# A change to a kernel

A Trainium2 kernel in Tile. Each change is traced through the code before it is run; then its result is given, and at the end why.

## The inputs

From the reference program:

~~~python
D_MODEL = 1024
BATCH = 1
SEQ = 512
DEPTH = 1
HEAD_DIM = 64
A_Q_HEADS = 8
A_KV_HEADS = 2
A_WINDOW = 128
B_GROUPS = ((128, 1), (512, 4), (2048, 16))
B_HEADS_PER_GROUP = 8
A_WIDTH = A_Q_HEADS * HEAD_DIM
B_WIDTH = B_HEADS_PER_GROUP * HEAD_DIM
N_BRANCHES = 2
N_BUCKETS = 32
MAX_DISTANCE = 1024
REL_HEADS = A_Q_HEADS + len(B_GROUPS) * B_HEADS_PER_GROUP
PROJ_SIZES = (A_WIDTH, A_KV_HEADS * HEAD_DIM, A_KV_HEADS * HEAD_DIM,
              len(B_GROUPS) * B_WIDTH, len(B_GROUPS) * B_WIDTH, len(B_GROUPS) * B_WIDTH,
              A_WIDTH, B_WIDTH, N_BRANCHES * D_MODEL)
IN_WIDTH = sum(PROJ_SIZES)
EPS = 1e-6
NEG_INF = -1e30
DEPTH_2 = 2
D_MIX = D_MODEL
A_HEADS = 4
A_WIDTH_2 = A_HEADS * HEAD_DIM
A_CHUNK = 128
B_HEADS = 8
B_DK = 64
B_DV = 64
B_WIDTH_2 = B_HEADS * B_DV
B_CONV = 4
B_CHUNK = 64
C_HEADS = 4
C_DK = 32
C_DV = 64
C_KEY = C_HEADS * C_DK
C_WIDTH = C_HEADS * C_DV
C_RANK = 16
C_TAU = 16.0
C_CHUNK = 64
D_FF = 2816
EPS_2 = 1e-5
def setup_inputs(seed=0):
    out = dict(first_inputs(seed))
    for name, value in second_inputs(seed + 1).items():
        if name != "x":
            out[name + "_2"] = value
    return out
def setup_inputs(seed=0):
    import zlib
    import numpy as np
    out = dict(_drawn_inputs(seed))
    spreads = {}
    factors = {'norm_gain': 8.0,
     'q_norm_a': 8.0,
     'k_norm_a': 8.0,
     'q_norm_b': 8.0,
     'k_norm_b': 8.0,
     'sink_a': 8.0,
     'b_merge': 8.0,
     'sgu_ln_g_2': 8.0,
     'sgu_ln_b_2': 58.326,
     'sgu_b_2': 3.52,
     'gdn_norm_g_2': 2.719,
     'gla_gate_up_2': 3.661,
     'gla_gate_b_2': 8.0,
     'gla_norm_g_2': 5.053}
    for name, (base, spread) in spreads.items():
        noise = np.random.default_rng([zlib.crc32(name.encode()), seed]).standard_normal(out[name].shape)
        drawn = base * np.exp(spread * noise) if base else spread * noise
        out[name] = jnp.asarray(drawn.astype(out[name].dtype))
    for name, factor in factors.items():
        out[name] = (out[name] * factor).astype(out[name].dtype)
    return out
~~~

## The kernel

This version passes the check below. Parts that the changes do not touch are left out, as marked.

~~~python
import math
from contextlib import ExitStack
import numpy as np
import concourse.bass as bass
import concourse.tile as tile
from concourse import mybir
from concourse.masks import make_identity
from concourse._compat import with_exitstack
F32 = mybir.dt.float32
F32R = mybir.dt.float32r
BF16 = mybir.dt.bfloat16
I32 = mybir.dt.int32
AF = mybir.ActivationFunctionType
ALU = mybir.AluOpType
AX = mybir.AxisListType
PSUM = bass.MemoryType.PSUM
DRAM = bass.MemoryType.DRAM
T = 512
D = 1024
NT = 4
NEG = -1e30
ALPHA = (2.0 * 2) ** 0.25
BIAS_SPECS = (
    (384, -128, 1, 128, 1),
    (256, -64, 1, 64, 1),
    (128, 0, 4, 64, 1),
    (128, 0, 4, 127, 4),
)
def _t5_bucket(rel):
    half, max_exact = 16, 8
    ret = (rel > 0).astype(np.int64) * half
    n = np.abs(rel)
    nf = np.maximum(n, max_exact).astype(np.float32)
    large = max_exact + (np.log(nf / np.float32(max_exact)) / np.float32(math.log(1024 / max_exact))
                         * np.float32(half - max_exact)).astype(np.int32)
    large = np.minimum(large, half - 1)
    return ret + np.where(n < max_exact, n, large)
def _onehot():
    oh = np.zeros((64, 4, 512), np.float32)
    for g, (w, off, stride, lim, mult) in enumerate(BIAS_SPECS):
        for i in range(w + 127):
            rel = (w - 1 - i) + off
            if abs(rel) <= lim and rel % mult == 0:
                oh[int(_t5_bucket(np.array(rel * stride))), g, i] = 1.0
            else:
                oh[32, g, i] = 1.0
    return oh
def _pairsel():
    e = np.zeros((128, 4, 128), np.float32)
    for p in range(4):
        for j in range(2):
            e[2 * p + j, p, j * 64:(j + 1) * 64] = 1.0
    return e
def _masks():
    m = np.arange(128)[:, None]
    i = np.arange(128)[None, :]
    same = (m // 64) == (i // 64)
    out = np.zeros((128, 6, 128), np.float32)
    out[:, 0] = same & (m <= i)
    out[:, 1] = m < 64
    out[:, 2] = m >= 64
    out[:, 3] = m <= i
    out[:, 4] = same & (m > i)
    out[:, 5, 0:64] = (m % 64) <= np.arange(64)[None, :]
    out[:, 5, 64] = (m[:, 0] // 16) % 2 == 0
    out[:, 5, 65] = (m[:, 0] // 16) % 2 == 1
    for b in range(4):
        out[:, 5, 68 + b] = (m[:, 0] // 16) % 4 == b
    out[:, 5, 66] = m[:, 0] < 64
    out[:, 5, 67] = m[:, 0] >= 64
    out[:, 5, 80:96] = (m % 16) == np.arange(16)[None, :]
    return out
def _blockdiag():
    return (np.arange(128)[:, None] // 32 == np.arange(256)[None, :] // 64).astype(np.float32)
def _gather():
    g = np.zeros((128, 15, 128), np.float32)
    for m in range(15):
        for j in range(128):
            g[16 * (j // 16) + m, m, j] = 1.0
    return g
CONSTS = {"c_onehot": _onehot(), "c_pairsel": _pairsel(), "c_masks": _masks(), "c_blockdiag": _blockdiag(),
          "c_gather": _gather()}
def build(ctx, tc, A, out, stage="all"):
    nc = tc.nc
    V, S, G, PE = nc.vector, nc.scalar, nc.gpsimd, nc.tensor
    const = ctx.enter_context(tc.tile_pool(name="const", bufs=1))
    xpool = ctx.enter_context(tc.tile_pool(name="xT", bufs=1))
    ident = const.tile([128, 128], F32, name="ident")
    make_identity(nc, ident)
    mhalf = const.tile([128, 16], F32, name="mhalf")
    nwt = const.tile([128, 4, 2, 16], F32, name="nwt")
    G.memset(mhalf, -0.5)
    xTh = xpool.tile([128, 8, T], F32R, name="xTh")
    xTl = xpool.tile([128, 8, T], F32R, name="xTl")
    uid = [0]
    def weights(es, nst, nw, side="left"):
        return pool(es, nm("w"), side), nst, nw
    def nm(s):
        uid[0] += 1
        return f"{s}{uid[0]}"
    def pool(es, name, side="left"):
        return es.enter_context(tc.tile_pool(name=name, bufs=1, side=side, reuse_waits="tile"))
    def mm(o, a, b, start=True, stop=True):
        PE.matmul(o, a, b, start=start, stop=stop)
    B = {}
    def banks(es, **n):
        B.clear()
        for name, bufs in n.items():
            B[name] = es.enter_context(tc.tile_pool(name=nm("ps" + name), bufs=bufs, space=PSUM, reuse_waits="tile"))
    def bank(name):
        return B[name].tile([128, 512], F32, tag="bank", name=nm(name))
    def mmbank():
        return bank("mm")
    def mxbank():
        return bank("mx")
    def bcast(t, n, total_shape=None):
        return t.unsqueeze(len(t.shape)).to_broadcast(list(t.shape) + [n])
    def rows(src):
        n = src.shape[-1]
        return bass.AP(tensor=src.tensor, offset=src.offset, ap=[[0, 128], [1, n]])
    def powhalf(o, i, mul, add, pool=False, pin=False):
        n = o.shape[-1]
        if n == 1 or pool:
            keep = tc.keep_in_program_order if pin else lambda ins: ins
            keep(G.tensor_scalar(out=o, in0=i, scalar1=mul, scalar2=add, op0=ALU.mult, op1=ALU.add))
            keep(G.tensor_tensor(out=o, in0=o, in1=mhalf[:, 0:n], op=ALU.pow))
            return
        uid[0] += 1
        x, t = (nwt[:, uid[0] % 4, j, 0:n] for j in range(2))
        V.tensor_scalar(out=x, in0=i, scalar1=mul, scalar2=add, op0=ALU.mult, op1=ALU.add)
        V.tensor_scalar(out=o.bitcast(I32), in0=x.bitcast(I32), scalar1=-0.5, scalar2=1597463007.0, op0=ALU.mult, op1=ALU.add)
        for _ in range(3):
            V.tensor_mul(t, o, o)
            V.scalar_tensor_tensor(out=t, in0=t, scalar=-0.5, in1=x, op0=ALU.mult, op1=ALU.mult)
            V.scalar_tensor_tensor(out=o, in0=t, scalar=1.5, in1=o, op0=ALU.add, op1=ALU.mult)
    def split(hi, lo, src, eng=None):
        S.activation(hi, src, AF.Copy)
        V.tensor_sub(lo, src, hi.bitcast(F32))
    class Piece:
        def __init__(self, src, k0, nk, c0, ncol, w=None):
            wp, nst, nw = w or WP
            self.hk = nk // 2
            self.parts = []
            for h in range(2):
                r = (k0 + h * self.hk) * 128
                st = wp.tile([128, self.hk, ncol], F32, tag="wst", name=nm("wst"), bufs=nst)
                nc.sync.dma_start(st, src[r:r + self.hk * 128, c0:c0 + ncol].rearrange("(k p) c -> p k c", p=128))
                hi = wp.tile([128, self.hk, ncol], F32R, tag="wh", name=nm("wh"), bufs=nw)
                lo = wp.tile([128, self.hk, ncol], F32R, tag="wl", name=nm("wl"), bufs=nw)
                split(hi, lo, st)
                self.parts.append((hi, lo))
        def at(self, k):
            hi, lo = self.parts[k // self.hk]
            return hi[:, k % self.hk, :], lo[:, k % self.hk, :]
    WP = weights(ctx, 2, 4)
    later = []
    def flush():
        todo = later[:]
        later.clear()
        for f in todo:
            f()
    def mm3(o, ah, al, bh, bl, start, stop):
        mm(o, al, bh, start, False)
        mm(o, ah, bl, False, False)
        mm(o, ah, bh, False, stop)
    def ws_block(src, c0, nm_, sink, nk=8, xh=None, xl=None):
        xh = xTh if xh is None else xh
        xl = xTl if xl is None else xl
        for m in range(0, nm_, 2):
            g = min(2, nm_ - m)
            pc = Piece(src, 0, nk, c0 + m * 128, g * 128)
            ps = [mmbank() for _ in range(g)]
            for kh in range(0, nk, pc.hk):
                for j in range(g):
                    for k in range(kh, kh + pc.hk):
                        wh, wl = pc.at(k)
                        mm3(ps[j], wh[:, j * 128:(j + 1) * 128], wl[:, j * 128:(j + 1) * 128],
                            xh[:, k, :], xl[:, k, :], k == 0, k == nk - 1)
            flush()
            for j in range(g):
                sink(m + j, ps[j])
    def as_pieces(src, c0, ncol, nk=8):
        per = 4 if ncol > 256 else 8
        return [Piece(src, k1, min(per, nk - k1), c0, ncol) for k1 in range(0, nk, per)]
    def as_block(src, c0, ncol, sink, tok, nk=8, xh=None, xl=None, pcs=None):
        xh = xTh if xh is None else xh
        xl = xTl if xl is None else xl
        per = 4 if ncol > 256 else 8
        pcs = pcs or as_pieces(src, c0, ncol, nk)
        hk = pcs[0].hk
        for t0 in range(0, NT, 2):
            ps = [mmbank() for _ in range(2)]
            for kh in range(0, nk, hk):
                for j in range(2):
                    for k in range(kh, kh + hk):
                        wh, wl = pcs[k // per].at(k % per)
                        mm3(ps[j][:, 0:ncol], xh[:, k, tok(t0 + j)], xl[:, k, tok(t0 + j)], wh, wl, k == 0, k == nk - 1)
            flush()
            for j in range(2):
                sink(t0 + j, ps[j][:, 0:ncol])
    def nat(t):
        return slice(t * 128, (t + 1) * 128)
    def perm(t):
        return slice(t, T, 4)
    def to_T(src, t):
        for h in range(2):
            half_T(src, t, h)
    def half_T(src, t, h):
        ps = mxbank()
        for j in range(4):
            PE.transpose(ps[:, j * 128:(j + 1) * 128], src[:, (4 * h + j) * 128:(4 * h + j + 1) * 128], ident)
        pv = ps.rearrange("p (k c) -> p k c", k=4)
        split(xTh[:, 4 * h:4 * h + 4, nat(t)], xTl[:, 4 * h:4 * h + 4, nat(t)], pv)
    def open_xr(side):
        A["xres"] = ExitStack()
        A["xr"] = pool(A["xres"], nm("xr"), side).tile([128, NT, D], F32, name=nm("xr"))
    def block1(ahead):
        w_in = A["w_in"][0]
        es0 = ExitStack()
        op = pool(es0, "b1o")
        esw = ExitStack()
        banks(esw, mm=3, mx=4, oa=1)
        dp = ctx.enter_context(tc.tile_pool(name="b1d", bufs=1, space=DRAM))
        esb = ExitStack()
        bp = pool(esb, "b1b", "right")
        oh = bp.tile([64, 4, 512], F32, name="oh")
        e32 = bp.tile([128, 4, 128], F32, name="e32")
        with tc.tile_pool(name="b1n", bufs=4, side="right", reuse_waits="tile") as np_:
            gb = np_.tile([128, D], F32, tag="gb", name="gb", bufs=1)
            nc.scalar.dma_start(gb, rows(A["norm_gain"][0]))
            def load(t):
                xt = np_.tile([128, D], F32, tag="xt", name=nm("xt"))
                nc.sync.dma_start(xt, A["x"][0, nat(t), :])
                return xt
            def normed(t, xt):
                hn = np_.tile([128, D], F32, tag="hn", name=nm("hn"))
                ss = np_.tile([128, 1], F32, tag="ss", name=nm("ss"))
                S.activation(hn, xt, AF.Square, accum_out=ss)
                rs = np_.tile([128, 1], F32, tag="rs", name=nm("rs"))
                powhalf(rs, ss, 1.0 / D, 1e-6, pin=True)
                for h in range(2):
                    hc = slice(h * 512, (h + 1) * 512)
                    V.scalar_tensor_tensor(out=hn[:, hc], in0=xt[:, hc], scalar=rs, in1=gb[:, hc], op0=ALU.mult, op1=ALU.mult)
                    half_T(hn, t, h)
            xs = [load(t) for t in range(2)]
            normed(0, xs[0])
            normed(1, xs[1])
            first = as_pieces(w_in, 0, 512)
            xs += [load(t) for t in range(2, 4)]
            normed(2, xs[2])
            normed(3, xs[3])
        gq = {}
        for br in "ab":
            g = op.tile([128, 2], F32, name=f"gqk{br}")
            for j, nme in enumerate(("q_norm_", "k_norm_")):
                for h in range(2):
                    nc.sync.dma_start(g[h * 64:(h + 1) * 64, j:j + 1], A[nme + br][0].unsqueeze(1))
            o = op.tile([128, 1], F32, name=f"gq{br}")
            G.tensor_tensor(out=o, in0=g[:, 0:1], in1=g[:, 1:2], op=ALU.mult)
            G.tensor_scalar(out=o, in0=o, scalar1=0.125, scalar2=None, op0=ALU.mult)
            gq[br] = o
        sinkb = op.tile([128, 8], F32, name="sinkb")
        nc.sync.dma_start(sinkb, rows(A["sink_a"][0]))
        scr = dp.tile([4, 8, 512], F32, name="scr")
        nc.scalar.dma_start(oh, A["c_onehot"])
        rb = bp.tile([64, 32], F32, name="rb")
        V.memset(rb[32:64], NEG)
        nc.scalar.dma_start(rb[0:32], A["rel_bias"])
        for g in range(4):
            ps = mxbank()
            mm(ps[0:8, :], rb[:, 8 * g:8 * g + 8], oh[:, g, :])
            vt = bp.tile([8, 512], F32, tag="vt", name=nm("vt"), bufs=2)
            S.activation(vt, ps[0:8, :], AF.Copy)
            nc.scalar.dma_start(scr[g], vt)
        psel = op.tile([128, 4, 128], F32R, name="psel")
        nc.scalar.dma_start(e32, A["c_pairsel"])
        S.activation(psel, e32, AF.Copy)
        esb.close()
        oT = [op.tile([128, 4, T], F32, name=f"oT{g}") for g in range(4)]
        mst = [op.tile([128, 4, 8], F32, name=f"mst{g}") for g in range(4)]
        dst = [op.tile([128, 4, 8], F32, name=f"dst{g}") for g in range(4)]
        es1 = ExitStack()
        ap = pool(es1, "b1a")
        kbd = ap.tile([128, 4, 2, T], F32, name="kbd")
        for p in range(4):
            G.memset(kbd[64:128, p, 0, :], 0.0)
            G.memset(kbd[0:64, p, 1, :], 0.0)
        qT = ap.tile([128, 4, T], F32, name="qT")
        def headnorm(ps, nh, outs=None):
            w = nh * 64
            qn = ap.tile([128, 512], F32, tag="qn", name=nm("qn"), bufs=4)
            S.activation(qn[:, 0:w], ps, AF.Copy)
            sq = ap.tile([128, 512], F32, tag="sq", name=nm("sq"), bufs=1)
            S.activation(sq[:, 0:w], qn[:, 0:w], AF.Square)
            ss = ap.tile([128, 8], F32, tag="ss", name=nm("ss"), bufs=3)
            V.tensor_reduce(out=ss[:, 0:nh], in_=sq[:, 0:w].rearrange("p (h d) -> p h d", h=nh), axis=AX.X, op=ALU.add)
            rs = ap.tile([128, 8], F32, tag="rs", name=nm("rs"), bufs=3)
            powhalf(rs[:, 0:nh], ss[:, 0:nh], 1.0 / 64, 1e-6)
            qv = qn[:, 0:w].rearrange("p (h d) -> p h d", h=nh)
            for o in outs or (qv,):
                V.tensor_tensor(out=o, in0=qv, in1=bcast(rs[:, 0:nh], 64), op=ALU.mult)
            return qn
        def group(g):
            br = "a" if g == 0 else "b"
            tok = perm if g >= 2 else nat
            W, off = BIAS_SPECS[g][0:2]
            npair = 1 if g == 0 else 4
            c_q = 0 if g == 0 else 768 + (g - 1) * 512
            c_k = 512 if g == 0 else 2304 + (g - 1) * 512
            c_v = 640 if g == 0 else 3840 + (g - 1) * 512
            bias = ap.tile([128, 8, W], F32, tag="bias", name=nm("bias"), bufs=1)
            nc.scalar.dma_start(bias, bass.AP(tensor=scr.tensor, offset=scr.offset + g * 8 * 512,
                                              ap=[[1, 128], [512, 8], [1, W]]))
            def put_q(t, ps):
                qn = headnorm(ps, 8)
                def post():
                    tp = mxbank()
                    for p in range(4):
                        PE.transpose(tp[:, p * 128:(p + 1) * 128], qn[:, p * 128:(p + 1) * 128], ident)
                    S.activation(qT[:, :, nat(t)], tp.rearrange("a (p c) -> a p c", p=4), AF.Copy, scale=gq[br])
                later.append(post)
            v = {}
            def put_k(t, ps):
                qn = headnorm(ps, 8)
                def post():
                    tp = mxbank()
                    for p in range(4):
                        PE.transpose(tp[:, p * 128:(p + 1) * 128], qn[:, p * 128:(p + 1) * 128], ident)
                    tv = tp.rearrange("a (p c) -> a p c", p=4)
                    S.activation(kbd[0:64, :, 0, nat(t)], tv[0:64], AF.Copy)
                    V.tensor_copy(kbd[64:128, :, 1, nat(t)], tv[64:128])
                later.append(post)
            def put_v(t, ps):
                v[t] = ap.tile([128, 512], F32, tag="v", name=nm("v"), bufs=7)
                S.activation(v[t][:, 0:ps.shape[-1]], ps, AF.Copy)
            def put_kva(t, ps):
                kd = ap.tile([128, 2, 2, 64], F32, tag="kd", name=nm("kd"), bufs=2)
                headnorm(ps[:, 0:128], 2, [kd[:, :, j, :] for j in range(2)])
                def post():
                    tp = mxbank()
                    for k in range(2):
                        PE.transpose(tp[:, k * 128:(k + 1) * 128], kd[:, k].rearrange("p j d -> p (j d)"), ident)
                    tv = tp[:, 0:256].rearrange("a (p c) -> a p c", p=2)
                    S.activation(kbd[0:64, 0:2, 0, nat(t)], tv[0:64], AF.Copy)
                    V.tensor_copy(kbd[64:128, 0:2, 1, nat(t)], tv[64:128])
                later.append(post)
                put_v(t, ps[:, 128:256])
            as_block(w_in, c_q, 512, put_q, tok, pcs=first if g == 0 else None)
            if g == 0:
                as_block(w_in, c_k, 256, put_kva, tok)
            else:
                as_block(w_in, c_k, 512, put_k, tok)
                as_block(w_in, c_v, 512, put_v, tok)
            flush()
            if g == 1:
                vsh = []
                for s in range(5):
                    vs = ap.tile([128, 512], F32, tag="v", name=nm("vsh"), bufs=7)
                    if s == 0:
                        G.memset(vs[0:64], 0.0)
                    else:
                        nc.scalar.dma_start(vs[0:64], v[s - 1][64:128])
                    if s == 4:
                        G.memset(vs[64:128], 0.0)
                    else:
                        nc.scalar.dma_start(vs[64:128], v[s][0:64])
                    vsh.append(vs)
            nchunk = W // 128
            def span(t):
                if g >= 2:
                    return 0, 128, t * 128
                k0 = t * 128 + off
                return max(0, -k0), min(W, T - k0), k0
            nmx, es, ets, oacc = {}, {}, {}, {}
            def scores(t, p):
                lo, hi, k0 = span(t)
                w = hi - lo
                if p == 0:
                    nmx[t] = ap.tile([128, 8], F32, tag="nmx", name=nm("nmx"), bufs=3)
                e = es[t, p] = ap.tile([128, 2, W], F32, tag="e", name=nm("e"), bufs=4)
                if g == 1 and w < W:
                    cut = (0, 64) if t == 0 else (192, 256)
                    G.memset(e[:, :, cut[0]:cut[1]], 0.0)
                kp = p // 2 if g == 0 else p
                if W == 384:
                    sv = []
                    for j in range(2):
                        sp = mxbank()
                        mm(sp[:, 0:w], qT[:, p, nat(t)], kbd[:, kp, j, k0 + lo:k0 + hi])
                        sv.append(sp[:, 0:w])
                else:
                    sp = mxbank()
                    mm(sp[:, 0:2 * w].rearrange("a (j c) -> a j c", j=2), qT[:, p, nat(t)],
                       kbd[:, kp, :, k0 + lo:k0 + hi])
                    sv = [sp[:, j * w:(j + 1) * w] for j in range(2)]
                h0 = 2 * p
                for j in range(2):
                    h = h0 + j
                    V.tensor_tensor_reduce(
                        out=e[:, j, lo:hi], in0=sv[j], in1=bias[:, h, W - hi:W - lo][:, ::-1], scale=1.0,
                        scalar=sinkb[:, h:h + 1] if g == 0 else -3e38, op0=ALU.add, op1=ALU.max,
                        accum_out=mst[g][:, t, h:h + 1])
                G.tensor_scalar(out=nmx[t][:, h0:h0 + 2], in0=mst[g][:, t, h0:h0 + 2], scalar1=-1.0, scalar2=None,
                                op0=ALU.mult)
                for j in range(2):
                    h = h0 + j
                    S.activation(e[:, j, lo:hi], e[:, j, lo:hi], AF.Exp, bias=nmx[t][:, h:h + 1],
                                 accum_out=dst[g][:, t, h:h + 1])
            def chunks(t):
                lo, hi, _ = span(t)
                return (lo // 128, -(-hi // 128)) if g == 0 else (0, nchunk)
            def turn(t, p):
                c_lo, c_hi = chunks(t)
                nch = c_hi - c_lo
                e = es[t, p]
                eTs = ets[t, p] = ap.tile([128, 2, 3, 128], F32, tag="eT", name=nm("eT"), bufs=3)
                if nch <= 2:
                    tp = mxbank()
                    for j in range(2):
                        for c in range(nch):
                            PE.transpose(tp[:, (j * nch + c) * 128:(j * nch + c + 1) * 128],
                                         e[:, j, (c_lo + c) * 128:(c_lo + c + 1) * 128], ident)
                    V.tensor_copy(eTs[:, :, 0:nch, :],
                                  tp[:, 0:2 * nch * 128].rearrange("a (j c q) -> a j c q", j=2, c=nch))
# ... lines 425 to 453 left out
        m1, d1 = (op.tile([128, 4, 8], F32, name=n) for n in ("m1", "d1"))
        for g in range(4):
            group(g)
            if g == 1:
                md = dp.tile([2, T, 8], F32, name="md")
                for i, (src, dst_) in enumerate(((mst[1], m1), (dst[1], d1))):
                    nc.scalar.dma_start(md[i].rearrange("(t p) h -> p t h", p=128), src)
                    nc.scalar.dma_start(dst_, md[i].rearrange("(p t) h -> p t h", t=4))
        gates = {}
        for br, c0 in (("a", 5376), ("b", 5888)):
            gates[br] = op.tile([128, 4, T], F32, name=f"gate{br}")
            def put_gate(p, ps, br=br):
                S.activation(gates[br][:, p, :], ps, AF.Copy)
            ws_block(w_in, c0, 4, put_gate)
        es1.close()
        es2 = ExitStack()
        yp = pool(es2, "b1y", "right")
        es3 = ExitStack()
        cp = pool(es3, "b1c")
        chl = {}
        def headrows(src, g):
            ps = mxbank()
            for t in range(NT):
                PE.transpose(ps[0:8, nat(t)], src[:, t, :], ident)
            ch = cp.tile([128, T], F32R, name=f"ch{g}")
            cl = cp.tile([128, T], F32R, name=f"cl{g}")
            G.memset(ch.bitcast(F32), 0.0)
            G.memset(cl.bitcast(F32), 0.0)
            split(ch[0:8], cl[0:8], ps[0:8, :])
            chl[g] = (ch, cl)
        ea = cp.tile([128, 4, 8], F32, name="ea")
        V.tensor_tensor(out=ea, in0=sinkb.unsqueeze(1).to_broadcast([128, 4, 8]), in1=mst[0], op=ALU.subtract)
        S.activation(ea, ea, AF.Exp)
        V.tensor_add(ea, ea, dst[0])
# ... lines 488 to 490 left out
        mx = cp.tile([128, 4, 8], F32, name="mxall")
        V.tensor_max(mx, mg_[1], mg_[2])
        V.tensor_max(mx, mx, mg_[3])
        den = cp.tile([128, 4, 8], F32, name="den")
# ... lines 495 to 504 left out
        bm = yp.tile([128, 16], F32, name="bm")
# ... lines 506 to 508 left out
        for br in "ab":
            yh[br] = yp.tile([128, 4, T], F32R, name=f"yh{br}")
            yl[br] = yp.tile([128, 4, T], F32R, name=f"yl{br}")
            gt = gates[br].rearrange("p k c -> p (k c)")
            S.activation(gt, gt, AF.Silu)
        def gate(br, groups):
            for p in range(4):
                y = cp.tile([128, T], F32, tag="y", name=nm("y"), bufs=3)
                for i, g in enumerate(groups):
                    cb = mxbank()
                    mm(cb, psel[:, p, :], chl[g][0], True, False)
                    mm(cb, psel[:, p, :], chl[g][1], False, True)
                    if g == 0:
                        V.tensor_mul(y, oT[g][:, p, :], cb)
                    else:
                        o = y if i == 0 else cp.tile([128, T], F32, tag="y2", name=nm("y2"), bufs=3)
# ... lines 525 to 527 left out
                        if i > 0:
                            G.tensor_tensor(out=y, in0=y, in1=o, op=ALU.add)
                G.tensor_tensor(out=y, in0=y, in1=gates[br][:, p, :], op=ALU.mult)
                split(yh[br][:, p, :], yl[br][:, p, :], y)
        gate("a", (0,))
        gate("b", (1, 2, 3))
        es3.close()
        es0.close()
        open_xr("left")
        mp = pool(es3, "b1m")
        mh = mp.tile([128, 8, T], F32R, name="mh")
        ml = mp.tile([128, 8, T], F32R, name="ml")
        sgm = {}
        def merge_gates(mg):
            for b in range(2):
                def sink(m, ps, b=b):
                    i = b * 8 + mg + m
                    s = sgm[i] = yp.tile([128, T], F32, tag="sgm", name=nm("sgm"), bufs=8)
                    S.activation(s, ps, AF.Sigmoid, bias=bm[:, i:i + 1])
                ws_block(w_in, 6400 + b * 1024 + mg * 128, 2, sink)
        def merge(mg):
            def sink_a(m, ps):
                V.tensor_mul(sgm[mg + m], sgm[mg + m], ps)
            def sink_b(m, ps):
                a, b = sgm[mg + m], sgm[8 + mg + m]
                V.tensor_mul(b, b, ps)
                G.tensor_tensor(out=a, in0=a, in1=b, op=ALU.add)
                split(mh[:, mg + m, :], ml[:, mg + m, :], a)
            ws_block(A["w_branch_a"][0], mg * 128, 2, sink_a, nk=4, xh=yh["a"], xl=yl["a"])
            ws_block(A["w_branch_b"][0], mg * 128, 2, sink_b, nk=4, xh=yh["b"], xl=yl["b"])
# ... lines 558 to 568 left out
            def sink(t, ps, h=h):
                xs = xr[:, t, h * 512:(h + 1) * 512]
                V.tensor_add(xs, xs, ps)
                def post():
                    half_T(xr[:, t, :], t, h)
                    S.activation(xs, xs, AF.Copy, scale=2 * ALPHA)
                later.append(post)
# ... lines 576 to 580 left out
    def lnorm(t, po, scale, g, b, pl, done):
        xs = A["xr"][:, t, :]
        st = pl.tile([128, 4], F32, tag="lnst", name=nm("lnst"), bufs=2)
# ... lines 584 to 589 left out
        xn = pl.tile([128, D], F32, tag="lnx", name=nm("lnx"), bufs=1)
        sq = pl.tile([128, D], BF16, tag="lnq", name=nm("lnq"), bufs=1)
# ... lines 592 to 598 left out
    def put_out(t, h):
        hc = slice(h * 512, (h + 1) * 512)
        nc.sync.dma_start(out[0, nat(t), hc], A["xr"][:, t, hc])
    def ln_rows(pl, names, l):
        o = []
        for n in names:
            r = pl.tile([128, D], F32, name=nm("lnr"))
            nc.scalar.dma_start(r, rows(A[n][l]))
            o.append(r)
        return o
    def next_tile(t, scale):
        to_T(A["xr"][:, t, :], t)
        S.activation(A["xr"][:, t, :], A["xr"][:, t, :], AF.Copy, scale=scale)
    def open_ffn(l, f, pre=None):
        es, w = pre[0:2] if pre else (ExitStack(), None)
        w = w or weights(es, 3, 5, "right")
        return es, w, [Piece(A[f"{f}_{n}_2"][l], 0, 8, 0, 256, wp) for n, wp in (("w1", w), ("w3", WP if pre else w))], []
    def hidden_tiles(pl, bufs):
        return tuple(pl.tile([128, 2, T], F32R, tag=n, name=nm(n), bufs=bufs) for n in ("hh", "hl"))
    def prod(o, pc, j, n0, n1):
        for k in range(8):
            wh, wl = pc.at(k)
            mm3(o, wh[:, j * 128:(j + 1) * 128], wl[:, j * 128:(j + 1) * 128], xTh[:, k, n0:n1],
                xTl[:, k, n0:n1], k == 0, k == 7)
    def act(sa, pa, pb, oh, ol):
        S.activation(sa, pa, AF.Silu)
        V.tensor_mul(sa, sa, pb)
        split(oh, ol, sa)
    def hidden_half(pl, pre, n0, bufs):
        if not pre[3]:
            pre[3].extend(hidden_tiles(pl, bufs))
        hh, hl = pre[3]
        ab = [mmbank().rearrange("p (j n) -> p j n", j=2) for _ in range(2)]
        for i in range(2):
            for j in range(2):
                prod(ab[i][:, j, :], pre[2][i], j, n0, n0 + 256)
        sa = pl.tile([128, T], F32, tag="sa", name=nm("sa"), bufs=min(bufs, 2)).rearrange("p (j n) -> p j n", j=2)
        act(sa, ab[0], ab[1], hh[:, :, n0:n0 + 256], hl[:, :, n0:n0 + 256])
    def ffn(l, f, ln, pre, ahead=None, scale=None):
        w1, w3, w2 = (A[f"{f}_{w}_2"][l] for w in ("w1", "w3", "w2"))
        xr = A["xr"]
        es, wf = pre[0:2]
        nxt = None
        esf = ExitStack()
        banks(esf, mm=3, mx=5)
        fp = pool(esf, nm("ffn"), "right")
        g, b = ln_rows(fp, (ln + "_g_2", ln + "_b_2"), l)
        def hidden(c):
# ... lines 647 to 652 left out
            for j in range(2):
                ab = [mmbank() for _ in range(2)]
                for i in range(2):
                    prod(ab[i], pcs[i], j, 0, T)
                act(fp.tile([128, T], F32, tag="sa", name=nm("sa"), bufs=2), ab[0], ab[1], hh[:, j, :], hl[:, j, :])
            return hh, hl
# ... lines 659 to 683 left out
        esf.close()
        if not nxt or nxt[0] is not es:
            es.close()
        return nxt
    def hview(ap_, h):
        return ap_.rearrange("p (h d) -> p h d", h=h)
    def mixer(l, pre, ahead=None, scale=None):
# ... lines 691 to 695 left out
        dp = es0.enter_context(tc.tile_pool(name=nm("mixd"), bufs=1, space=DRAM))
        od = dp.tile([T, 2, 256], F32, name=nm("od"))
        xd = dp.tile([T, D], F32, name=nm("xd"))
        yd = dp.tile([T, D], F32, name=nm("yd"))
# ... lines 700 to 702 left out
        M = pool(es0, nm("mix"))
        mk = M.tile([128, 2, 128], F32, name=nm("mk"))
# ... lines 705 to 707 left out
        def gates_(n):
            return M.tile([128, NT, 8], F32, name=nm(n))
# ... lines 710 to 712 left out
        C = pool(esc, nm("mixc"), "right")
        es1 = ExitStack()
        P1 = pool(es1, nm("mixa"))
        mk1 = P1.tile([128, 4, 128], F32, name=nm("mk"))
        nc.scalar.dma_start(mk1, A["c_masks"][:, 0:4])
        tri, ch0, ch1, triu = (mk1[:, i] for i in range(4))
        aa = P1.tile([128, NT, 512], F32, name=nm("aa"))
        def flat(a):
            return a.rearrange("p t c -> p (t c)")
        def softplus_neg(o, z):
            V.scalar_tensor_tensor(out=o, in0=z, scalar=-1.0, in1=z, op0=ALU.mult, op1=ALU.min)
            S.activation(o, o, AF.Exp)
            S.activation(o, o, AF.Ln, bias=1.0)
        cw48 = C.tile([48, 128], F32, name=nm("cw48"))
# ... lines 727 to 729 left out
        cw = C.tile([128, 4, 12], F32, name=nm("cw"))
        S.activation(cw.rearrange("p k c -> p (k c)"), ps[:, 0:48], AF.Copy)
        msc = P1.tile([128, NT, 800], F32, name=nm("msc"))
        def put0(t, ps):
            S.activation(msc[:, t, 0:512], ps, AF.Copy)
        def put1(t, ps):
            S.activation(msc[:, t, 512:800], ps, AF.Copy)
        as_block(w, 2560, 512, put0, nat, pcs=pre)
        as_block(w, 3072, 288, put1, nat)
        dtb = P1.tile([128, 2, 8], F32, name=nm("dtb"))
# ... lines 740 to 745 left out
        gup = P1.tile([16, 128], F32, name=nm("gup"))
        nc.scalar.dma_start(gup, A["gla_gate_up_2"][l])
        gbr = P1.tile([128, 128], F32, name=nm("gbr"))
        nc.scalar.dma_start(gbr, rows(A["gla_gate_b_2"][l]))
        gng = P1.tile([128, 64], F32, name=nm("gng"))
        nc.scalar.dma_start(gng, rows(A["gla_norm_g_2"][l]))
        bd = P1.tile([128, 256], F32, name=nm("bd"))
        nc.scalar.dma_start(bd, A["c_blockdiag"])
        qb = P1.tile([128, NT, 4, 128], F32, name=nm("qb"))
# ... lines 755 to 757 left out
        def g1(n, *shape):
            return P1.tile([128, *shape], F32, name=nm("gl" + n))
        def g2(n, *shape, bufs=2):
            return P1.tile([128, *shape], F32, tag=f"gl{n}", name=nm("gl" + n), bufs=bufs)
# ... lines 762 to 764 left out
        glT = P1.tile([16, T], F32, name=nm("glT"))
# ... lines 766 to 776 left out
        V.scalar_tensor_tensor(out=flat(la), in0=flat(zl), scalar=0.0, in1=flat(la), op0=ALU.min, op1=ALU.subtract)
        eb, ei, es = zl, g1("ei", NT, 128), g1("es", NT, 128)
        gtc = g1("gtc", NT, 2)
        ps = bank("fl")
# ... lines 781 to 784 left out
        mm(ps, suf, flat(la))
        S.activation(flat(es), ps, AF.Exp, scale=1.0 / 16)
        ps = bank("fl")
        for t in range(NT):
# ... lines 789 to 800 left out
        G.tensor_scalar(out=flat(egq), in0=flat(eg), scalar1=0.125, scalar2=None, op0=ALU.mult)
        for o, f in ((ekl, low), (ekh, high)):
            G.tensor_scalar(out=flat(o), in0=flat(ekd), scalar1=f, scalar2=None, op0=ALU.mult)
        gtv = gts.rearrange("q t (a p) -> q t a p", a=2)
        for a, cm in enumerate((ch0, ch1)):
            ps = bank("fl")
            mm(ps[:, 0:32], cm, flat(lg))
# ... lines 808 to 811 left out
        V.tensor_mul(ei, ei, ck)
        V.tensor_mul(es, es, ck)
        kdm = g1("kdm", NT, 2, 128)
        for a, f in enumerate((low, high)):
            G.tensor_scalar(out=kdm[:, :, a], in0=es, scalar1=f, scalar2=None, op0=ALU.mult)
        qdT, kiT = g1("qdT", T), la
        for src, dst_ in ((eb, qdT), (ei, flat(kiT))):
# ... lines 819 to 857 left out
        G.tensor_tensor(out=cr.rearrange("p t (h d) -> p t h d", h=4), in0=cr.rearrange("p t (h d) -> p t h d", h=4),
                        in1=gng.unsqueeze(1).unsqueeze(1).to_broadcast([128, NT, 4, 64]), op=ALU.mult)
# ... lines 860 to 867 left out
        ws = P1.tile([128, 4, 128], F32, name=nm("ws"))
# ... lines 869 to 874 left out
        sb4 = P1.tile([4, 128], F32, name=nm("sb4"))
# ... lines 876 to 878 left out
        sbT = P1.tile([128, 4], F32, name=nm("sbT"))
        S.activation(sbT, ps[:, 0:4], AF.Copy)
        lgr = P1.tile([128, 2, 256], F32, name=nm("lgr"))
        nc.scalar.dma_start(lgr[:, 0, :], rows(A["sgu_ln_g_2"][l]))
        nc.scalar.dma_start(lgr[:, 1, :], rows(A["sgu_ln_b_2"][l]))
        def put_a(t, ps):
            S.activation(aa[:, t], ps, AF.Copy)
# ... lines 886 to 888 left out
        mv = P1.tile([128, NT, 2], F32, name=nm("amv"))
        rs = P1.tile([128, NT], F32, name=nm("ars"))
# ... lines 891 to 904 left out
        nc.scalar.dma_start(od[:, 0, :].rearrange("(t p) c -> p t c", p=128), au)
        es1.close()
        gng2 = M.tile([128, 1], F32, name=nm("gng2"))
        for j in range(2):
# ... lines 909 to 911 left out
        def put_qkv(kind, p, ps):
            if kind == 3:
                if p % 2 == 0:
                    zs[p // 2] = (M if p else C).tile([128, 2, T], F32, name=nm("zs"))
# ... lines 916 to 918 left out
            y = C.tile([128, T], F32, tag="cy", name=nm("cy"), bufs=3)
# ... lines 920 to 925 left out
            def post():
                tp = bank("fl")
                for t in range(NT):
                    PE.transpose(tp[:, nat(t)], y[:, nat(t)], ident)
                vk[p] = C.tile([128, NT, 2, 2, 64], F32, tag="vk", name=nm("vk"), bufs=3)
                V.tensor_tensor(out=vk[p][:, :, :, 0, :], in0=tp.rearrange("a (t j d) -> a t j d", t=NT, j=2),
                                in1=beta[:, :, 2 * p:2 * p + 2].unsqueeze(3).to_broadcast([128, NT, 2, 64]), op=ALU.mult)
# ... lines 933 to 940 left out
            def norms():
                ss = C.tile([128, 16], F32, tag="css", name=nm("css"), bufs=2)
                tvs = []
                for i, (p, y) in enumerate(two):
# ... lines 945 to 947 left out
                    o = (qtok if kind == 0 else ktok)[p] = C.tile([128, NT, 2, 64], F32, tag="tk", name=nm("tk"), bufs=4)
# ... lines 949 to 951 left out
                powhalf(ss, ss, 1.0, 1e-6)
                for i, (o, tv) in enumerate(tvs):
                    sv = ss[:, 8 * i:8 * i + 8].rearrange("a (t j) -> a t j", j=2)
                    V.tensor_tensor(out=o, in0=tv, in1=sv.unsqueeze(3).to_broadcast([128, NT, 2, 64]), op=ALU.mult)
            later.append(norms)
        es3 = ExitStack()
        P3 = pool(es3, nm("mixs"))
        es2 = ExitStack()
        P2 = pool(es2, nm("mixb"))
        gth = P2.tile([128, 15, 128], F32R, name=nm("gth"))
        mvz = P2.tile([128, NT, 2, 2, 2, 64], F32, name=nm("mvz"))
        for t in range(NT):
            G.memset(mvz[:, t], 0.0)
        y64s = [P2.tile([128, 8, 128], F32, name=nm("y64")) for _ in range(2)]
        ssts = [[P3.tile([128, 128], F32, name=nm("sst")) for _ in range(2)] for _ in range(2)]
        us = [P3.tile([128, NT, 128], F32, name=nm("u")) for _ in range(2)]
# ... lines 968 to 970 left out
        def t2(n):
            return P2.tile([128, NT, 2, 64], F32, tag="t2", name=nm(n), bufs=7)
        def sm(n, wd):
            return P2.tile([128, 8, wd], F32, tag=f"sm{wd}", name=nm(n), bufs=16 if wd == 32 else 6)
        def t3(n, tag, shape, bufs=2):
            return P3.tile(shape, F32, tag=tag, name=nm(n), bufs=bufs)
        def units(a):
            return a.rearrange("p t j d -> p (t j d)")
        wT, qT, ub, kd, PT = {}, {}, {}, {}, {}
        both = []
        def heads(p):
# ... lines 982 to 986 left out
            def perhead(a):
                return a[:, :, hs].unsqueeze(3).to_broadcast(c64)
            def overhead(a):
                return a.unsqueeze(1).unsqueeze(1).to_broadcast(c64)
            lgm = t2("lgm")
            E = PT[p] = t3("PT", "PT", [128, NT, 2, 64], 4)
# ... lines 993 to 1028 left out
            if p % 2 == 0:
                both[:] = [P2.tile([128, 16, 16], dt, tag=n, name=nm(n), bufs=1) for n, dt in
# ... lines 1031 to 1052 left out
            for m0 in range(0, 15, 2):
                ms = range(m0, min(15, m0 + 2))
                if p % 2 == 1:
                    gps = bank("gd").rearrange("a (m h s) -> a m h s", m=2, h=16)
                    for m in ms:
                        for i, part in enumerate((mch, mcl)):
                            mm(gps[:, m - m0], gth[:, m, :], part, i == 0, i == 1)
                yield 1
# ... lines 1061 to 1128 left out
        def scan(p):
# ... lines 1130 to 1132 left out
            for n in range(8):
# ... lines 1134 to 1146 left out
                else:
                    mm(ps[r, 0:128], wT[p][:, tk], so)
                    V.tensor_tensor(out=u[r, t], in0=ubt, in1=ps[r, 0:128], op=ALU.subtract)
                    mm(po[r, c0:c0 + 128], qT[p][:, tk], so, first, False)
                yield 1
                if n < 7:
# ... lines 1153 to 1167 left out
        def outputs(b, h):
# ... lines 1169 to 1172 left out
            V.tensor_reduce(out=ss, in_=o.rearrange("a t j d -> a (t j) d"), axis=AX.X, op=ALU.add)
            powhalf(ss, ss, 1.0 / 64, 1e-5, True)
            def scaled():
                V.tensor_tensor(out=o.rearrange("a t j d -> a (t j) d"), in0=po.rearrange("a (u d) -> a u d", d=64),
                                in1=bcast(ss, 64), op=ALU.mult)
                later.append(turned)
            def turned():
                tp = bank("fl")
                for i in range(4):
                    PE.transpose(tp[:, nat(i)], o[:, i].rearrange("a j d -> a (j d)"), ident)
                hc = slice(h * 256, h * 256 + 256)
                z = zs[b][:, :, hc]
                V.scalar_tensor_tensor(out=z, in0=tp.rearrange("a (w c) -> a w c", w=2), scalar=gng2, in1=z,
                                       op0=ALU.mult, op1=ALU.mult)
                ks = slice(2 + 2 * b, 4 + 2 * b)
                split(xTh[:, ks, hc], xTl[:, ks, hc], z)
            later.append(scaled)
        def weave(*gens, fill=None, every=1):
            gens, n = list(gens), 0
            while gens:
# ... lines 1193 to 1195 left out
                n += 1
                if fill is not None and n % every == 0:
                    next(fill, 0)
                if n % 3 == 2:
                    flush()
            for _ in fill or ():
                pass
            flush()
        def qkvz(kinds, m0, m1):
            for kind in kinds:
                ws_block(w, (512, 1024, 1536, 2048)[kind] + m0 * 128, m1 - m0,
                         lambda m, ps, kind=kind: put_qkv(kind, m0 + m, ps))
        wo = A["w_out_2"][l]
        def wout(ks, pcs, t, h, po, start=True, stop=True):
            hc = slice(h * 512, (h + 1) * 512)
            for k in ks:
                wh, wl = pcs[k - k % 2].at(k % 2)
                mm3(po, xTh[:, k, nat(t)], xTl[:, k, nat(t)], wh[:, hc], wl[:, hc], start and k == ks[0], stop and k == ks[-1])
            return po
        def pieces(ks):
            return {k: Piece(wo, k, 2, 0, 1024) for k in ks[::2]}
        held = dict.fromkeys(((0, 0), (0, 1), (1, 0)))
        pcs = {}
        def ac():
            for t in range(NT):
                oa = C.tile([128, 4, 128], F32, tag="cy", name=nm("oa"), bufs=3)
# ... lines 1222 to 1230 left out
            for t in range(NT):
                for h in range(2):
# ... lines 1233 to 1236 left out
                    ya = C.tile([128, 512], F32, tag="cy", name=nm("ya"), bufs=3)
# ... lines 1238 to 1242 left out
        for m in range(0, 15, 4):
            n = min(4, 15 - m)
            gs = C.tile([128, 4, 128], F32, tag="cy", name=nm("gs"), bufs=3)
# ... lines 1246 to 1250 left out
        def fills():
            for p in range(1, 4):
                qkvz((3,), p, p + 1)
                yield 1
            yield from ac()
        weave(scan(0), scan(1), heads(2), heads(3), fill=fills(), every=2)
        es2.close()
        esc.close()
        open_xr("right")
        xr = A["xr"]
        es4 = ExitStack()
        P4 = pool(es4, nm("mixo"))
        for t in range(NT):
            if (t, 0) in held and (t, 1) in held:
# ... lines 1265 to 1269 left out
        def start():
            for k in (0, 6):
                for t, h in held:
                    if k == 0:
                        held[t, h] = mmbank()
                    wout((k, k + 1), pcs, t, h, held[t, h], k == 0, False)
                    yield 1
                pcs.update(pieces((2 + k // 3, 3 + k // 3)))
        weave(scan(2), scan(3), fill=start(), every=2)
        flush()
        g, b = ln_rows(P4, ("ln2_g_2", "ln2_b_2"), l)
# ... lines 1281 to 1288 left out
        if ahead:
            hidden_half(pool(nxt[0], nm("hid"), "right"), nxt, 0, 1)
            B["mx"] = B["gd"]
            next_tile(2, scale)
# ... lines 1293 to 1298 left out
    A = dict(A)
# ... lines 1300 to 1303 left out
    def opener(i):
        return lambda *a: opens[order[i][0][0]](order[i][1], *a)
    pre = block1(opener(0))
    for i, (name, l) in enumerate(order):
        if name == stage or i == len(order) - 1:
            runs[name[0]](l, pre)
# ... lines 1310 to 1312 left out
@with_exitstack
def blocks_kernel(ctx: ExitStack, tc: tile.TileContext, args, out):
    build(ctx, tc, args, out)
_INS = ['x', 'norm_gain', 'w_in', 'q_norm_a', 'k_norm_a', 'q_norm_b', 'k_norm_b', 'sink_a', 'rel_bias', 'w_branch_a',
        'w_branch_b', 'b_merge', 'w_out', 'ffn1_w1_2', 'ffn1_w3_2', 'ffn1_w2_2', 'ln1_g_2', 'ln1_b_2', 'w_in_2',
# ... lines 1318 to 1320 left out
def kernel(**inputs):
    import concourse.bacc as bacc
    from concourse.bass_utils import run_bass_kernel_spmd
    nc = bacc.Bacc("TRN2", target_bir_lowering=False, num_devices=1)
    arrays, args = {}, {}
    for name in _INS + list(CONSTS):
        a = np.ascontiguousarray(CONSTS[name] if name in CONSTS else inputs[name])
        arrays[f"in_{name}_dram"] = a
        args[name] = nc.dram_tensor(f"in_{name}_dram", a.shape, mybir.dt.from_np(a.dtype), kind="ExternalInput").ap()
    out = nc.dram_tensor("out_0_dram", (1, T, D), F32, kind="ExternalOutput").ap()
# ... lines 1331 to 1335 left out
~~~

## The check

Each version is built for the chip and then run in the instruction-level simulator with its race detector on. The run must end, and the outputs must be finite and agree with the reference within bounds. A version can fail by a data race, a semaphore race, a deadlock, NaN or inf, wrong values, a read of memory that it has not written, or a refusal by the build. The simulator fills memory that was never written with NaN and refuses most reads of bytes that still belong to an earlier tile. Tile gives a tile its slot at its first write; tiles of one tag take their slots in the order in which the code first writes them, while other ready work may be reordered; a deadlock over slots is found when the kernel is built. The race detector takes semaphore waits and drains, with what follows from them, as order. Queue order serves between TensorE's matmuls and transposes, except in the row-tile case below; on another engine it does not order a compute instruction's write after an earlier compute instruction's read, whatever the distance. It also counts as data races, when nothing orders them, two engines on one PSUM bank and 32-partition quadrant, reads included; two matmuls from different row tiles of one tiling mode into one bank and quadrant; and two Pool instructions in which different Q7 cores both read or both write the same 16 partitions, the cores being counted from each operand's start partition. A wait on an engine's compute instruction covers its earlier compute instructions. Most reads of SBUF or PSUM bytes last written under another tensor's name are refused, padding included.

## Change 1, to the kernel above

~~~diff
--- before.py
+++ after.py
@@ -80,11 +80,17 @@
     return g
 CONSTS = {"c_onehot": _onehot(), "c_pairsel": _pairsel(), "c_masks": _masks(), "c_blockdiag": _blockdiag(),
           "c_gather": _gather()}
+ALIGN = 128
+class Aligned:
+    def __init__(self, pool):
+        self.pool = pool
+    def tile(self, shape, dtype, **how):
+        return self.pool.tile(shape, dtype, align_bytes=ALIGN, **how)
 def build(ctx, tc, A, out, stage="all"):
     nc = tc.nc
     V, S, G, PE = nc.vector, nc.scalar, nc.gpsimd, nc.tensor
-    const = ctx.enter_context(tc.tile_pool(name="const", bufs=1))
-    xpool = ctx.enter_context(tc.tile_pool(name="xT", bufs=1))
+    const = Aligned(ctx.enter_context(tc.tile_pool(name="const", bufs=1)))
+    xpool = Aligned(ctx.enter_context(tc.tile_pool(name="xT", bufs=1)))
     ident = const.tile([128, 128], F32, name="ident")
     make_identity(nc, ident)
     mhalf = const.tile([128, 16], F32, name="mhalf")
@@ -99,7 +105,7 @@
         uid[0] += 1
         return f"{s}{uid[0]}"
     def pool(es, name, side="left"):
-        return es.enter_context(tc.tile_pool(name=name, bufs=1, side=side, reuse_waits="tile"))
+        return Aligned(es.enter_context(tc.tile_pool(name=name, bufs=1, side=side, reuse_waits="tile")))
     def mm(o, a, b, start=True, stop=True):
         PE.matmul(o, a, b, start=start, stop=stop)
     B = {}
@@ -226,6 +232,7 @@
         oh = bp.tile([64, 4, 512], F32, name="oh")
         e32 = bp.tile([128, 4, 128], F32, name="e32")
         with tc.tile_pool(name="b1n", bufs=4, side="right", reuse_waits="tile") as np_:
+            np_ = Aligned(np_)
             gb = np_.tile([128, D], F32, tag="gb", name="gb", bufs=1)
             nc.scalar.dma_start(gb, rows(A["norm_gain"][0]))
             def load(t):
~~~

### Trace

1. The diff, hunk by hunk.
- Hunk 1 adds `ALIGN = 128` and class `Aligned`, whose `tile` forwards shape, dtype and keywords, and adds `align_bytes=ALIGN`. The pools `const` and `xpool` are wrapped: tiles `ident`, `mhalf`, `nwt`, `xTh`, `xTl`.
- Hunk 2 wraps the result of `pool(es, name, side)`: every SBUF pool opened through it (among them weights, b1o, b1b, b1a, b1y, b1c, the mixer and ffn pools).
- Hunk 3 wraps `np_` inside block1's `with`: tags gb, xt, hn, ss, rs.
- PSUM pools (`banks`) and DRAM pools (`dp`) are not wrapped. No shape, tag, buffer count, index or instruction is altered.

2. Is any use of a wrapped pool other than `.tile` broken? The printed uses are `pool(es0, "b1o")` followed by `op.tile(...)`, `wp.tile(..., tag="wst", name=..., bufs=nst)`, `pl.tile(...)`, and `pool(A["xres"], nm("xr"), side).tile(...)`. All go through `tile` with shape and dtype positional. `enter_context` receives the raw pool before wrapping, so scopes still close. `np_ = Aligned(np_)` rebinds inside the with-block, and `load` and `normed` close over the rebound name. `M if p else C` chooses between two wrapped objects. This closes at the line `return self.pool.tile(shape, dtype, align_bytes=ALIGN, **how)`.

3. Could the default tag change? A default tag can come from a variable name at the call site, and the call site is now inside `Aligned.tile`. The printed untagged tiles all carry `name=`, for example `oT = [op.tile([128, 4, T], F32, name=f"oT{g}") for g in range(4)]`. Those four are live together in a `bufs=1` pool, so in the passing kernel the name, not the variable, must separate them. Names are forwarded through `**how`. Nothing here merges slots.

4. What does alignment do to sizes? SBUF tiles are normally padded to 32 bytes per partition. Any tile whose byte count is a multiple of 128 is unaffected; a 4-, 8-, 32- or 64-byte tile now occupies a 128-byte place. The question is whether some phase lacks room. The Trainium skill's SBUF page gives 224 KiB active per partition less 16 KiB descriptor scratch, about 208 KiB = 212,992 bytes usable. The largest phase printed nearly in full is block1's attention, with b1o and b1a both open.

5. Tiles live for the whole kernel, before the change:
- const: ident 512, mhalf 16×4 = 64, nwt 4×2×16×4 = 512. Sum 1,088.
- xT: 2 × 8×512×4 = 32,768.
- WP = `weights(ctx, 2, 4)`: the largest half piece is 4,096 bytes (2×512×4, 4×256×4, or 1×1024×4). Slots 2+4+4 = 10, so 40,960.
Subtotal 74,816.

6. Pool b1o before the change:
- gqka, gqa, gqkb, gqb: 8 or 4 bytes, padded to 32 each, 128.
- sinkb 32; psel 2,048; oT 4×8,192 = 32,768.
- mst 4×128 and dst 4×128 = 1,024; m1 and d1 256.
- gatesa and gatesb 2×8,192 = 16,384. They belong to b1o, which stays open while b1a is open, so they share the space with b1a.
Subtotal 52,640.

7. Pool b1a before the change:
- kbd 4×2×512×4 = 16,384; qT 8,192; qn 4×2,048 = 8,192; sq 2,048.
- ss 3×32, rs 3×32, nmx 3×32 = 288.
- bias at W=384: 8×384×4 = 12,288; v 7×2,048 = 14,336; kd 2×1,024 = 2,048.
- e 4×(2×384×4 = 3,072) = 12,288; eT 3×3,072 = 9,216.
Subtotal 85,280. Lines 425 to 453 are left out, and any tile there could only add to this.

8. Total before: 74,816 + 52,640 + 85,280 = 212,736. That leaves 256 bytes under 212,992, which agrees with the passing kernel fitting. The right-side pools b1n and b1b are gone by then: `with` has ended and `esb.close()` precedes `es1`. The pool yp opens only after `es1.close()`.

9. Growth at 128 bytes:
- mhalf 64 → 128: +64.
- The four gq tiles 32 → 128: +384; sinkb 32 → 128: +96.
- ss, rs and nmx, nine slots 32 → 128: +864.
Total +1,408, giving 214,144, which is 1,152 bytes beyond 212,992.

10. Does the finding depend on how slots of one tag are rounded? If only the start of each tag's run is aligned, ss, rs and nmx go from 96 to 128 each, +96 in place of +864. Growth is then 64 + 480 + 96 = 640, still above 256. If tiles were byte-packed before, with no 32-byte padding, the four gq tiles and sinkb are 24 + 32 = 56 bytes, and the total is 212,632 with 360 free. After the change those five starts alone cost 640 in place of 56, or +584. Each reading overflows, and unseen tiles could only narrow the margin.

11. Could b1a release space in time? Its pool stays open for all four `group(g)` calls and through `ws_block(w_in, c0, 4, put_gate)`. `bias` and `e` are sized to the largest tile of their tag (W=384 in group 0), so the later 128-wide groups do not shrink them. Nothing recovers the excess.

12. Remaining places, briefly. b1n adds 8 small slots × 96 = 768 in a phase that holds only the base pools, b1o and b1b, before b1a opens, so it has ample room. In the mixer, `sm` with wd=32 is 128 bytes and unaffected, while `css` at 64 bytes and small ones such as `gng2` and `sbT` grow. That total cannot be formed because declarations are left out. Values are untouched, since no instruction changed.

13. Weighing: the one fault found is space. It is met at build, before any simulation, and follows from sums over printed declarations: about 214,144 bytes against 212,992. What remains uncertain is the builder's exact limit and default padding. The forecast is that the build refuses the kernel for lack of SBUF space in block1, where b1o and b1a are open together.

Verdict before the run: the build refuses it (chance of passing: 9 in 100).

### Result

The version was refused by the build.

~~~text
ValueError: Not enough space for pool "b1a" with 85.25 kb per partition, max_allocated=0 in MemoryType.SB. There was 80.03125 kb per partition left
  Pool allocated at kernel.py:108
  line 1339, in kernel: blocks_kernel(tc, args, out)
~~~

## Trying a fix

Steps 9 and 10 found this overflow. The message asks 85.25 kb (87,296 bytes) for `b1a` with 80.03125 kb (81,952) left: 5,344 short, more than their growth explains. This repair supplies that room and spares small tiles, which alignment inflates; `wst` and `qn` slots supply the room.

~~~diff
--- before.py
+++ after.py
@@ -86,5 +86,7 @@
         self.pool = pool
     def tile(self, shape, dtype, **how):
-        return self.pool.tile(shape, dtype, align_bytes=ALIGN, **how)
+        if math.prod(shape[1:]) >= ALIGN:
+            how["align_bytes"] = ALIGN
+        return self.pool.tile(shape, dtype, **how)
 def build(ctx, tc, A, out, stage="all"):
     nc = tc.nc
@@ -159,5 +161,5 @@
             hi, lo = self.parts[k // self.hk]
             return hi[:, k % self.hk, :], lo[:, k % self.hk, :]
-    WP = weights(ctx, 2, 4)
+    WP = weights(ctx, 1, 4)
     later = []
     def flush():
@@ -296,5 +298,5 @@
         def headnorm(ps, nh, outs=None):
             w = nh * 64
-            qn = ap.tile([128, 512], F32, tag="qn", name=nm("qn"), bufs=4)
+            qn = ap.tile([128, 512], F32, tag="qn", name=nm("qn"), bufs=3)
             S.activation(qn[:, 0:w], ps, AF.Copy)
             sq = ap.tile([128, 512], F32, tag="sq", name=nm("sq"), bufs=1)
~~~

One `wst` slot frees 4,096 bytes and one `qn` slot 2,048, together above the 5,344 missing, before the small tiles shrink. Each `st` is split right after its load, and `flush` places the transposes of one `qn` pair before the next pair, so the remaining slots should not deadlock. The main risk is a later mixer or ffn pool, whose declarations are partly left out; small tiles without alignment and the smaller `WP` ease it. Chance of passing: 80 in 100.

The patched version passed the check.

The run confirms that the patched version builds and passes; it was not run on a chip. The patch cures the fault. Three hunks ran together, so none is proven alone. It gives up alignment for tiles below 128 elements per partition, `mst` and `dst` included: the test compares elements with `ALIGN`, a byte count, so fp32 tiles under 512 bytes are skipped. With one `wst` slot in `WP`, the next load there can no longer overlap the split of the last.

## Why change 1 failed

The refusal compares the whole request of `b1a` with the room left for it, and the request is larger. Before the change block1 fitted because small slots took 32 bytes each and large tiles carried no alignment.

Rounding of small slots does not explain the whole request. `b1a` grew from 85,280 by 2,016 bytes, of which `ss`, `rs` and `nmx` give 864. The other 1,152 equals 96 bytes for each of its twelve printed tags, likely alignment slack. The same account outside `b1a` gives 30 tags at 96, plus 64 for `mhalf` and 480 for five small tiles: 3,424. It agrees with the room reported if 160 bytes of 212,992 are already taken. Both the slack and the 160 bytes are inference; the passing run does not separate them.

On a chip. The build refuses this version, so no program exists and nothing reaches a chip.

The trace in hindsight. Steps 8 and 9 decided it: a nearly full block1 and growth beyond the spare bytes. The pool and cause are right, the amounts too small.

Step 4, "is unaffected": the reported sizes fit if each tag, large ones included, costs 96 more. Step 9, "Total +1,408, giving 214,144": by that account growth is 5,440, giving 218,176; "1,152 bytes beyond": 5,344. Step 13 repeats 214,144. Step 8, "leaves 256 bytes": 96, if 160 are already taken. Step 12, "b1n adds 8 small slots × 96 = 768": five tags' slack makes 1,248, by the same inference. The same step's "`sm` with wd=32 is 128 bytes" is false: `P2.tile([128, 8, wd], F32` makes 8×32×4 = 1,024 bytes per partition.

Step 7 allowed for further tiles in lines 425 to 453. By the same account none is needed: the printed tags alone reproduce 87,296.

To carry over. When a change adds or raises `align_bytes`, add up the fullest phase and compare it with the room there is, counting both the rounding of small slots and possible slack for every tag, large tiles included.
